# A change to a kernel

A Trainium2 kernel in raw Bass. Each change is traced through the code before it is run; then its result is given, and at the end why.

## The inputs

From the reference program:

~~~python
D_MODEL = 1024
BATCH = 1
SEQ = 2048
DEPTH = 1
DEC_BATCH = 8
DEC_SEQ = 8
PAST_LEN = 8192
PAGE_SIZE = 128
MIX_WIDTH = D_MODEL
ATT_WIDTH = MIX_WIDTH // 2
HEAD_DIM = 64
N_HEADS = ATT_WIDTH // HEAD_DIM
POOL_WIDTH = MIX_WIDTH - ATT_WIDTH
POOL_WINDOWS = (2, 4, 8, 16)
N_POOL_GROUPS = len(POOL_WINDOWS)
POOL_GROUP_DIM = POOL_WIDTH // N_POOL_GROUPS
MAX_WINDOW = max(POOL_WINDOWS)
IN_WIDTH = 3 * ATT_WIDTH + N_HEADS + POOL_WIDTH
D_FF = ((8 * D_MODEL // 3 + 127) // 128) * 128
CONV_WIDTH = 3
Q_BLOCK = 128
LN_EPS = 1e-5
ATTN_SCALE = HEAD_DIM ** -0.5
ALPHA = (2 * DEPTH) ** 0.25
BETA = (8 * DEPTH) ** -0.25
FORGET_BIAS_MIN = 3.0
FORGET_BIAS_MAX = 10.0
FORGET_W_SCALE = 0.1
NEG_INF = -1e30
kernel_name = "hymba_fox_pool_convffn_step"
~~~

The reference program's inputs, by name, type and shape:

~~~text
x_prompt: float32 [1, 2048, 1024]
x_sample: float32 [8, 8, 1024]
cache_k: float32 [1, 640, 128, 8, 64]
cache_v: float32 [1, 640, 128, 8, 64]
cache_logf: float32 [1, 640, 128, 8]
state_pool: float32 [1, 8, 15, 512]
state_conv: float32 [1, 8, 2, 5632]
page_table: int32 [8, 64]
w_in: float32 [1, 1024, 2056]
b_f: float32 [1, 8]
w_pool: float32 [1, 4, 128, 128]
pool_scale: float32 [1, 512]
w_out: float32 [1, 1024, 1024]
ln1_g: float32 [1, 1024]
ln1_b: float32 [1, 1024]
w_up: float32 [1, 1024, 5632]
b_up: float32 [1, 5632]
w_conv: float32 [1, 3, 5632]
b_conv: float32 [1, 5632]
w_down: float32 [1, 2816, 1024]
ln2_g: float32 [1, 1024]
ln2_b: float32 [1, 1024]
~~~

## The kernel

This version passes the check below. Parts that the changes do not touch are left out, as marked.

~~~python
from contextlib import ExitStack
import numpy as np
import concourse.bass as bass
from concourse import mybir
F32 = mybir.dt.float32
BF16 = mybir.dt.bfloat16
F32R = mybir.dt.float32r
I32 = mybir.dt.int32
ALU = mybir.AluOpType
ACT = mybir.ActivationFunctionType
AXX = mybir.AxisListType.X
P = 128
D = 1024
DC = D // P
SEQ = 2048
NB, NT = 8, 8
S = NB * NT
H, HD = 8, 64
AW = H * HD
AC = AW // P
PW = 512
G = 4
MAXW = 16
IW = 3 * AW + H + PW
UO = 3 * AW + H
FF = 2816
FC = FF // P
# ... lines 28 to 30 left out
TILES = SEQ // P
SCALE = HD ** -0.5
ALPHA = 2.0 ** 0.25
EPS = 1e-5
# ... lines 35 to 40 stand in the diff
    def __init__(self, nc, ctx, tag):
        self.nc, self.ctx, self.tag, self.sems = nc, ctx, tag, []
        ctx.callback(self.clear)
    def sb(self, name, shape, dt=F32):
        return self.ctx.enter_context(self.nc.sbuf_tensor(f"{self.tag}_{name}", shape, dt))
    def ps(self, name, shape, dt=F32):
        return self.ctx.enter_context(self.nc.psum_tensor(f"{self.tag}_ps_{name}", shape, dt))
    def sem(self, name):
        self.sems.append(self.nc.alloc_semaphore(name=f"{self.tag}_{name}"))
        return self.sems[-1]
# ... lines 51 to 54 left out
class Link:
    def __init__(self, eng, sem):
        self.eng, self.sem, self.base, self.n = eng, sem, 0, 0
    def __call__(self, ins):
        self.n += 1
        ins.then_inc(self.sem, 1)
        self.eng.wait_ge(self.sem, self.base + self.n)
    def enter(self, base):
        self.base, self.n = base, 0
def stage_project(nc, io, sc, persist):
    NG = 5
# ... lines 66 to 68 left out
    NT1 = TILES + 1
# ... lines 70 to 75 left out
    def evacuated(eng, groups, p_act, p_dve):
        if n_act(groups):
            eng.wait_ge(p_act, n_act(groups))
        if n_dve(groups):
            eng.wait_ge(p_dve, n_dve(groups))
    with ExitStack() as ctx:
        m = Mem(nc, ctx, "A")
        ident, fgate, uTs = persist["ident"], persist["fgate"], persist["uTs"]
        w_hi, w_lo = m.sb("w_hi", [P, DC, IW], F32R), m.sb("w_lo", [P, DC, IW], F32R)
        xin = m.sb("xin", [P, DC, P])
        x_hi, x_lo = m.sb("x_hi", [P, 2, DC, P], F32R), m.sb("x_lo", [P, 2, DC, P], F32R)
        prow = m.sb("prow", [P, 2, IW])
        early = m.sb("early", [P, 4608])
        qk = early[:, 0:2048].rearrange("p (a c t) -> p a c t", a=4, c=AC)
        vcat = early[:, 2048:3072].rearrange("p (h a d) -> p h a d", h=H, a=2)
        wout, stp = early[:, 3072:4096], early[:, 4096:4608]
        HALO = MAXW
        ut = m.sb("ut", [P, G, HALO + P])
        wa, wb = m.sb("wa", [P, G, HALO + P]), m.sb("wb", [P, G, HALO + P])
        pooled = m.sb("pooled", [P, G, P])
# ... lines 96 to 101 stand in the diff
        raw_in = [m.sem(f"raw_in{c}") for c in range(DC)]
        w_hi_done, w_lo_done = m.sem("w_hi_done"), m.sem("w_lo_done")
        x_in, st_in = m.sem("x_in"), m.sem("st_in")
        x_hi_done, x_lo_done = m.sem("x_hi_done"), m.sem("x_lo_done")
        proj, p_act, p_dve = m.sem("proj"), m.sem("p_act"), m.sem("p_dve")
        turned, hi_out, lo_out = m.sem("turned"), m.sem("hi_out"), m.sem("lo_out")
        row_stored = [m.sem("row_stored0"), m.sem("row_stored1")]
        qk_stored, v_stored, u_stored = m.sem("qk_stored"), m.sem("v_stored"), m.sem("u_stored")
        gate_kept, v_hi_done, v_cat = m.sem("gate_kept"), m.sem("v_hi_done"), m.sem("v_cat")
# ... lines 111 to 116 stand in the diff
        SPAN = 4
        RAWS, FIRST_X = 4, 4
        def raw_w(c):
            return prow[:, c % RAWS, :] if c % RAWS < 2 else early[:, (c % RAWS - 2) * IW:(c % RAWS - 1) * IW]
        def product(t, g):
            return ps_t[:, g - 2, 0:GC[g]] if t == 0 and g >= BANKS else ps_p[:, (NG * t + g) % BANKS, 0:GC[g]]
        block = ctx.enter_context(nc.Block())
        @block.sync
        def _(sp):
# ... lines 126 to 129 left out
            def load(t):
# ... lines 131 to 134 left out
                else:
                    sp.dma_start(xin[:, :, 0:S], io["xT_sample"]).then_inc(x_in, 16)
# ... lines 137 to 144 left out
            load(1)
            for c in range(RAWS, DC):
                load_w(c)
# ... lines 148 to 153 stand in the diff
                    load(t + 2)
                evacuated(sp, NG * t + 4, p_act, p_dve)
                sp.dma_start(io["k_prompt"][rows, :], row[:, AW:2 * AW]).then_inc(row_stored[t % 2], 16)
                sp.dma_start(io["v_prompt"][rows, :], row[:, 2 * AW:3 * AW]).then_inc(row_stored[t % 2], 16)
                if t == TILES - 1:
                    evacuated(sp, NG * TILES, p_act, p_dve)
                    sp.dma_start(io["pool_prompt"], row[P - (MAXW - 1):P, UO:IW]).then_inc(st_done, 16)
# ... lines 161 to 164 left out
                sp.dma_start(sc["qk"][:, :, :, rows].rearrange("a c p t -> p (a c) t"),
                             qk[:, :, :, :].rearrange("p a c t -> p (a c) t")).then_inc(qk_stored, 16)
# ... lines 167 to 171 left out
                                 wout[:, :].rearrange("p (r k) -> p r k", k=32)).then_inc(w_stored, 16)
            samp = prow[:, TILES % 2, :]
            evacuated(sp, NG * NT1, p_act, p_dve)
# ... lines 175 to 187 stand in the diff
                sp.wait_ge(done, 16 * TILES)
            sp.wait_ge(w_stored, 16 * TILES // SPAN)
        @block.tensor
        def _(pe):
            def project(t, g):
                k = NG * t + g
                if g == 0:
                    pe.wait_ge(x_lo_done, t + 1)
                if k >= BANKS:
                    old = k - BANKS
                    by_act = old % NG in BY_ACT
                    pe.wait_ge(p_act if by_act else p_dve, n_act(old + 1) if by_act else n_dve(old + 1))
                out, cols = product(t, g), slice(GO[g], GO[g] + GC[g])
# ... lines 201 to 216 left out
            def later_pages(i, t):
# ... lines 218 to 220 left out
                nc.tensor.matmul(ps_t[:, 0, 0:H], latep[:, :], lin[:, i % 2, 0:H], start=True, stop=True).then_inc(after_pe, 1)
# ... lines 222 to 253 left out
        def row_free(eng, t):
            if t == 0 or t == 1:
                eng.wait_ge(w_lo_done, DC - RAWS + 1 + t)
            else:
                eng.wait_ge(row_stored[t % 2], 32 * (t // 2))
                eng.wait_ge(v_cat, t - 1)
                eng.wait_ge(turned, t - 1)
        @block.scalar
        def _(act):
            def x_out(t):
                act.wait_ge(x_in, 16 * (t + 1))
                if t >= 2:
                    act.wait_ge(proj, NG * (t - 1))
                nc.scalar.copy(x_hi[:, t % 2, :, :], xin[:, :, :]).then_inc(x_hi_done, 1)
            def out(t, g):
# ... lines 269 to 272 left out
                nc.scalar.copy(prow[:, t % 2, GO[g]:GO[g] + GC[g]], product(t, g)).then_inc(p_act, 1)
            def turned_out(t):
# ... lines 275 to 278 left out
                for j in range(2):
                    nc.scalar.copy(qk[:, 2 * j, :, :].rearrange("p c t -> p (c t)").bitcast(F32R), ps_t[:, j, :])
                nc.scalar.copy(ut[:, :, HALO:], ps_t[:, 2, :].rearrange("p (c t) -> p c t", c=G)).then_inc(hi_out, 1)
# ... lines 282 to 287 left out
            for t in range(NT1):
                for g in range(NG):
                    if g in BY_ACT:
                        out(t, g)
                    if g == 0 and t:
# ... lines 293 to 298 stand in the diff
                dve.wait_ge(x_hi_done, t + 1)
                nc.vector.tensor_tensor(x_lo[:, t % 2, :, :], xin[:, :, :], x_hi[:, t % 2, :, :].bitcast(F32),
                                        ALU.subtract).then_inc(x_lo_done, 1)
            def out(t, g):
                k = NG * t + g
# ... lines 304 to 306 left out
                nc.vector.tensor_copy(prow[:, t % 2, GO[g]:GO[g] + GC[g]], product(t, g)).then_inc(p_dve, 1)
            def turned_rest(t):
                dve.wait_ge(hi_out, t + 1)
                for j in range(2):
                    last = nc.vector.tensor_tensor(qk[:, 2 * j + 1, :, :].rearrange("p c t -> p (c t)").bitcast(F32R),
                                                   ps_t[:, j, :], qk[:, 2 * j, :, :].rearrange("p c t -> p (c t)"),
# ... lines 313 to 315 left out
            def cached_forget(t, g):
                i, k = t // SPAN, NG * (t % SPAN) + g
                cur = lin[:, i % 2, :]
                n = PAGE * H
# ... lines 320 to 328 left out
                if k == 9:
                    dve.wait_ge(after_pe, i + 1)
                    nc.vector.tensor_scalar(after[:, :], ps_t[:, 0, 0:H], 1.0 / SCALE, None, ALU.mult).then_inc(after_read, 1)
# ... lines 332 to 341 left out
            def window_sums(t):
# ... lines 343 to 346 left out
                for k in range(G):
                    sh, lo = 1 << k, 2 * (1 << k) - 1
                    dst = wa if k % 2 == 0 else wb
                    link(nc.vector.tensor_tensor(dst[:, k:, lo:n], src[:, k:, lo:n], src[:, k:, lo - sh:n - sh], ALU.add))
                    src = dst
                if t == 0:
                    dve.wait_ge(cnt_in, 16)
                    for g in range(G):
                        dst = wa if g % 2 == 0 else wb
# ... lines 356 to 359 left out
                for g in range(G):
                    dst = wa if g % 2 == 0 else wb
# ... lines 362 to 374 left out
            for t in range(NT1):
                for g in range(NG):
# ... lines 377 to 380 left out
                    if g == 2 and 0 < t < NT1 - 1:
# ... lines 382 to 388 left out
            for g in range(G):
                nc.vector.tensor_copy(full[:, g, :, MAXW - 1:MAXW - 1 + NT],
                                      ps_t[:, 1, g * S:(g + 1) * S].rearrange("p (b t) -> p b t", b=NB))
                nc.vector.tensor_copy(full[:, g, :, 0:MAXW - 1],
                                      ps_t[:, 2, g * P:g * P + NB * (MAXW - 1)]
                                      .rearrange("p (b t) -> p b t", b=NB)).then_inc(tail_copied, 1)
        @block.gpsimd
        def _(pool):
            def gather(i):
                if i >= 2:
# ... lines 399 to 404 stand in the diff
            for t in range(TILES):
                if t in (SPAN, 2 * SPAN):
                    gather(t // SPAN + 1)
                evacuated(pool, NG * t + 4, p_act, p_dve)
                row = prow[:, t % 2, :]
                nc.gpsimd.tensor_copy(fgate[:, t, :], row[:, 3 * AW:UO]).then_inc(gate_kept, 1)
                if t:
                    pool.wait_ge(v_stored, 16 * t)
                v = row[:, 2 * AW:3 * AW].rearrange("p (h d) -> p h d", h=H)
# ... lines 414 to 416 left out
            evacuated(pool, NG * TILES + 4, p_act, p_dve)
            nc.gpsimd.tensor_copy(fgate[0:S, TILES, :], prow[0:S, TILES % 2, 3 * AW:UO])
def log1p_terms(nc, link, t, w, w2, acc):
# ... lines 420 to 422 left out
    link(nc.vector.tensor_tensor(w2, w, w, ALU.mult))
    link(nc.vector.tensor_scalar(acc, w2, 1.0 / 17, 1.0 / 15, ALU.mult, ALU.add))
    for n in (13, 11, 9, 7, 5, 3, 1):
# ... lines 426 to 441 stand in the diff
        fgate, uTs, identb, q2, k2 = (persist[n] for n in ("fgate", "uTs", "identb", "q2", "k2"))
        NF = (TILES + 1) * H
        f = fgate[:, :, :].rearrange("p t h -> p (t h)")
        bias = persist["bias"]
        mag, ex, w, w2, lp = (m.sb(n, [P, NF]) for n in ("mag", "ex", "w", "w2", "lp"))
        lf = f
        upto = m.sb("upto", [P, P])
        before = m.sb("before", [P, P])
        uptos = m.sb("uptos", [S, S])
        ones = m.sb("ones", [P, P])
        pooled = m.sb("pooled", [P, G, S])
# ... lines 453 to 455 left out
        wp, wpT = m.sb("wp", [P, G, P]), m.sb("wpT", [P, G, P])
        w_out = m.sb("w_out", [P, G, D])
        fold = persist["att"][:, 8:16, :].rearrange("p (g a) c -> p g (a c)", g=G)
        psc = m.sb("psc", [P, G])
        sa, sb_ = m.sb("sa", [P, NB, MAXW - 1 + NT]), m.sb("sb", [P, NB, MAXW - 1 + NT])
        q4 = m.sb("q4", [P, 2, AW])
        qT = m.sb("qT", [P, 2, 16, 32])
        qseq = persist["att"][:, 6:8, :].rearrange("p a (s f q) -> p (a s) f q", s=NB // 2, f=16)
        ks = m.sb("ks", [32, 2, AW])
        kT = m.sb("kT", [32, 2, 16, 32])
        ncs, ncT = m.sb("ncs", [32, 2, 32]), m.sb("ncT", [32, 2, 32])
        sel = m.sb("sel", [32, 2, P])
        nmask, rowmask = m.sb("nmask", [P, 32], BF16), m.sb("rowmask", [P, NB])
# ... lines 469 to 471 left out
        ps_w = m.ps("w", [P, G, P])
# ... lines 473 to 476 left out
        wo_in = [m.sem(f"wo_in{g}") for g in range(G)]
        fold_done, fold_out = m.sem("fold_done"), m.sem("fold_out")
        z_ready, ex_ready = m.sem("z_ready"), m.sem("ex_ready")
        lf_ready = m.sem("lf_ready")
        tot_ready, tot_out = m.sem("tot_ready"), m.sem("tot_out")
        c_ready, cs_ready = m.sem("c_ready"), m.sem("cs_ready")
        pooled_ready, stored, fold_stored = m.sem("pooled_ready"), m.sem("stored"), persist["fold_stored"]
# ... lines 484 to 490 stand in the diff
        def _(sp):
            sp.dma_start(upto[:, :], io["c_upto"]).then_inc(consts, 16)
# ... lines 493 to 514 stand in the diff
            link = Link(dve, chain)
            nc.vector.memset(ones[:, :], 1.0)
            nc.vector.memset(ncs[:, :, :], 0.0).then_inc(zero, 1)
            link(nc.vector.memset(fgate[S:P, TILES, :], 0.0))
            link(nc.vector.tensor_tensor(fgate[:, :, :], fgate[:, :, :],
                                         bias.unsqueeze(1).to_broadcast([P, TILES + 1, H]), ALU.add))
            link(nc.vector.tensor_scalar(mag[:, :], f, -1.0, None, ALU.mult))
            nc.vector.tensor_tensor(mag[:, :], mag[:, :], f, ALU.max).then_inc(z_ready, 1)
            dve.wait_ge(ex_ready, 1)
            log1p_terms(nc, link, ex[:, :], w[:, :], w2[:, :], lp[:, :])
# ... lines 525 to 533 left out
            for g in range(2):
                last = nc.vector.tensor_scalar(ncs[:, g, 0:H], ps_s[32 * g:32 * g + 32, P:P + H], -1.0 / SCALE, None, ALU.mult)
# ... lines 536 to 543 left out
            dve.wait_ge(ks_in, 16)
            nc.vector.transpose(kT[:, :, :, :], ks[:, :, :].rearrange("p g (f t) -> p g f t", t=32))
            nc.vector.transpose(ncT[:, :, :], ncs[:, :, :]).then_inc(kT_ready, 1)
            for g in range(G):
                srcs = uTs[:, g, :, :]
                for k in range(g + 1):
# ... lines 550 to 552 left out
                    link(nc.vector.tensor_tensor(dsts[:, :, lo:], srcs[:, :, lo:],
                                                 srcs[:, :, lo - sh:MAXW - 1 + NT - sh], ALU.add))
                    srcs = dsts[:, :, :]
                nc.vector.scalar_tensor_tensor(
                    pooled[:, g, :].rearrange("p (b t) -> p b t", b=NB), srcs[:, :, MAXW - 1:],
                    0.5 ** (g + 1), uTs[:, g, :, MAXW - 1:], ALU.mult, ALU.subtract).then_inc(pooled_ready, 1)
                dve.wait_ge(pooled_ready, g + 1)
            dve.wait_ge(cin, 48)
            dve.wait_ge(n_done, 1)
            for s in range(NB):
                nc.vector.tensor_scalar(persist["snew"][:, s, :, :], ps_n[:, s // 4, :, :], rowmask[:, s:s + 1], None, ALU.add)
        @block.scalar
# ... lines 565 to 575 stand in the diff
                last = nc.scalar.activation(wpT[:, g, :], ps_w[:, g, :], ACT.Copy, scale=psc[:, g:g + 1])
            last.then_inc(wp_scaled, 1)
            def queries():
# ... lines 579 to 584 left out
                act.dma_start(sc["qseq"].rearrange("s p c -> p s c"), qseq[:, :, :, :].rearrange("p s f q -> p s (f q)"))\
                    .then_inc(q_stored, 16)
            for g in range(G):
                act.wait_ge(fold_done, g + 1)
                for half in range(2):
                    nc.scalar.copy(fold[:, g, half * 512:(half + 1) * 512], ps_f[:, g % 2, half, :]).then_inc(fold_out, 1)
# ... lines 591 to 593 left out
        def _(pe):
            def folded(g):
                pe.wait_ge(wp_scaled, 1)
                pe.wait_ge(wo_in[g], 16)
                if g >= 2:
                    pe.wait_ge(fold_out, 2 * g - 2)
# ... lines 600 to 610 left out
            nc.tensor.matmul(ps_s[:, 0:P], lf[:, 0:P], ones[:, :], start=True, stop=True).then_inc(tot_ready, 1)
            pe.wait_ge(tot_out, 1)
            nc.tensor.matmul(ps_s[0:S, P:P + H], uptos[:, :], lf[0:S, P:NF], start=True, stop=True)
            nc.tensor.matmul(ps_c[:, 0:P], lf[:, 0:P], upto[:, :], start=True, stop=False)
            nc.tensor.matmul(ps_c[:, 0:P], before[:, :], tot[:, :], start=False, stop=True).then_inc(c_ready, 1)
            def new_keys():
                pe.wait_ge(cin, 48)
                pe.wait_ge(qT_ready, 1)
                pe.wait_ge(kT_ready, 1)
                for g in range(2):
                    for st in range(2):
                        out = ps_n[:, g, st, :]
                        nc.tensor.matmul(out, sel[:, st, :], ncT[:, g, :], start=True, stop=False, skip_group_check=True)
                        nc.tensor.matmul(out, identb[:, :], nmask[:, :], start=False, stop=False, skip_group_check=True)
# ... lines 625 to 630 left out
            folded(1)
            folded(2)
            folded(3)
# ... lines 634 to 642 stand in the diff
    steps = [4 * g + 4 for _, g in groups]
    first_t = [sum(steps[:n]) for n in range(NGR + 1)]
    NTR = first_t[NGR]
# ... lines 646 to 648 left out
    SBANKS, TBANKS = 3, 4
# ... lines 650 to 708 left out
    with ExitStack() as ctx:
        m = Mem(nc, ctx, "C")
        ident, causal, identb, att = persist["ident"], persist["causal"], persist["identb"], persist["att"]
        qs, ks, q2, k2, head_in = (persist[n] for n in ("qs", "ks", "q2", "k2", "head_in"))
# ... lines 713 to 716 left out
        both = m.sb("both", [P, HD])
# ... lines 718 to 730 left out
        def _(sp):
            sp.dma_start(both[0:HD, :], io["c_ident"][0:HD, 0:HD]).then_inc(c_in, 16)
            sp.dma_start(both[HD:P, :], io["c_ident"][0:HD, 0:HD]).then_inc(c_in, 16)
            lf = persist["fgate"]
            sp.dma_start(io["logf_prompt"].rearrange("(t p) h -> p t h", p=P), lf[:, 0:TILES, :]).then_inc(logf_out, 16)
            sp.dma_start(io["logf_sample"], lf[0:S, TILES, :]).then_inc(logf_out, 16)
            for h in range(H):
                par = h % 2
# ... lines 739 to 746 stand in the diff
            sp.dma_start(persist["raw"][1][:, :], io["w_out"][0, 0:P, :]).then_inc(persist["w0_in"], 16)
            sp.wait_ge(logf_out, 32)
        @block.tensor
        def _(pe):
# ... lines 751 to 758 stand in the diff
                if p >= SBANKS:
                    pe.wait_ge(s_copied, p - SBANKS + 1)
                out, keys = ps_s[:, p % SBANKS, 0:w], slice(o, o + w)
                diagonal = keys.stop == (q + 1) * P
                nc.tensor.matmul(out, qs[:, par, cols], ks[:, par, keys], start=True, stop=False, skip_group_check=True)
                last = nc.tensor.matmul(out, q2[:, par, cols], k2[:, par, keys], start=False, stop=not diagonal,
# ... lines 765 to 817 left out
        def _(dve):
# ... lines 819 to 839 left out
            def normalise(n):
# ... lines 841 to 849 left out
                if n == 1:
                    dve.wait_ge(persist["q_stored"], 16)
                if n == 2:
                    dve.wait_ge(persist["fold_stored"], 16 * G)
                nc.vector.tensor_tensor(att[:, 4 * g:4 * g + 4, h * HD:(h + 1) * HD],
                                        ps_t[:, nat_tick[n] % TBANKS, 0:4 * HD].rearrange("p (r d) -> p r d", r=4),
                                        rec[:, n % 4, :].unsqueeze(2).to_broadcast([P, 4, HD]), ALU.mult).then_inc(t_free, 1)
# ... lines 857 to 903 left out
class Norm:
# ... lines 905 to 912 left out
    def vector(self, dve, link, r, n, k, rows):
# ... lines 914 to 920 left out
        nc.vector.tensor_scalar(var, mv[0:rows, k, 1:2], EPS, None, ALU.add).then_inc(self.var_ready, 1)
# ... lines 922 to 929 left out
        nc.vector.scalar_tensor_tensor(r, r, inv, self.shift[0:rows, :], ALU.mult, ALU.add).then_inc(self.gained, 1)
# ... lines 931 to 936 left out
def stage_mix_prompt(nc, io, sc, persist):
    FIRST = TB // P
    def puts(n):
        return 16 * n + 16 * max(0, n - FIRST // 2)
    with ExitStack() as ctx:
# ... lines 942 to 973 left out
        def _(sp):
            def load(t):
                par = t % 2
                if t >= 2:
                    sp.wait_ge(p_lo, t - 1)
                sp.dma_start(pin[:, par, :, :], sc["poolT"][t]).then_inc(p_in[par], 16)
                if t >= 2:
                    sp.wait_ge(y_read, t - 1)
                sp.dma_start(xin[:, par, :], io["x_prompt"][0, t * P:(t + 1) * P, :]).then_inc(x_in[par], 16)
# ... lines 983 to 997 left out
        def _(pe):
# ... lines 999 to 1004 left out
            def normed_transposes(t):
                pe.wait_ge(norm.gained, t + 1)
                if t:
                    pe.wait_ge(rT_copied, t)
                    pe.wait_ge(x_split, min(t, FIRST))
# ... lines 1010 to 1044 left out
        def _(act):
# ... lines 1046 to 1048 left out
            def att_high(t):
# ... lines 1050 to 1052 left out
                nc.scalar.copy(e_hi[:, t % 2, 0:AC, :].rearrange("p c t -> p (c t)"), ps_a[:, t % 2, :]).then_inc(a_hi, 1)
            def pool_high(t):
# ... lines 1055 to 1057 left out
                nc.scalar.copy(e_hi[:, t % 2, AC:DC, :], pin[:, t % 2, :, :]).then_inc(p_hi, 1)
            def finish(t):
                par = t % 2
                act.wait_ge(rT_done, t + 1)
                if t >= 2:
                    act.wait_ge(stored[par], puts(t // 2))
# ... lines 1064 to 1067 left out
                act.dma_start(sc["x1"][t * P:(t + 1) * P, :], r[:, par, :]).then_inc(stored[par], 16)
# ... lines 1069 to 1071 left out
                act.dma_start(sc["x1T"][t], rT[:, par, :, :]).then_inc(stored[par], 16)
# ... lines 1073 to 1085 left out
            for par in range(2):
                act.wait_ge(stored[par], puts(TILES // 2))
        @block.vector
        def _(dve):
# ... lines 1090 to 1107 left out
            for t in range(TILES):
                par = t % 2
# ... lines 1110 to 1112 left out
                dve.wait_ge(x_in[par], 16 * (t // 2) + 16)
                if t >= 2:
                    dve.wait_ge(stored[par], puts(t // 2))
# ... lines 1116 to 1174 left out
def stage_ffn_decode(nc, io, sc, persist):
    N, TPB, RAW, UN, PARTS = TB, TB // P, 3, NPG // 4, NPG // 4 + 1
# ... lines 1177 to 1179 left out
    LATE = FC - TPB
# ... lines 1181 to 1212 left out
    with ExitStack() as ctx:
# ... lines 1214 to 1229 left out
        rows = [r[:, :, :], g[:, LATE:FC, :]]
# ... lines 1231 to 1237 left out
        qs, qbd, forget = persist["q_seq"], m.sb("qbd", [P, 16, 32]), m.sb("forget", [P, 2, 2, P])
# ... lines 1239 to 1250 left out
        coef_in, x_in, r_in, cin, ids_in = (
            m.sem(n) for n in ("coef_in", "x_in", "r_in", "cin", "ids_in"))
# ... lines 1253 to 1293 left out
        def _(sp):
            def load_w(unit):
# ... lines 1296 to 1298 left out
                dst = raw[unit % RAW][:, :]
                if i < 2 * FC:
                    src = up_weights(io, i)
                else:
# ... lines 1303 to 1305 left out
                    dst = dst.rearrange("p (a c) -> p a c", a=2)
                sp.dma_start(dst, src).then_inc(raw_in[unit % RAW], 16)
# ... lines 1308 to 1311 left out
            def load_r(b, w):
                src = sc["x1"][TB * b:TB * (b + 1), w * 512:(w + 1) * 512].rearrange("(t p) c -> p t c", p=P)
                if w == 0:
                    sp.wait_ge(stored, 16 * 2 * TPB * b)
                    sp.dma_start(rows[0], src).then_inc(r_in, 16)
                else:
                    sp.wait_ge(g_lo_done, SWEEPS * FC * b + FC + TPB)
                    sp.dma_start(rows[1], src).then_inc(r_late_in, 16)
# ... lines 1320 to 1322 left out
            for dst, name in ((lsel[:, :, :], "c_lsel"), (osel[:, :, :], "c_osel")):
                sp.dma_start(dst, io[name]).then_inc(cin, 16)
            sp.dma_start(gain[:, :], io["ln2_g"].partition_broadcast(P).rearrange("p a d -> p (a d)")).then_inc(norm.rows_in, 16)
            sp.dma_start(shift[:, :], io["ln2_b"].partition_broadcast(P).rearrange("p a d -> p (a d)")).then_inc(norm.rows_in, 16)
            for q in range(NQ):
# ... lines 1328 to 1330 left out
                if b == BLOCKS - 1 and not is_up(q) and down(q) == MIX_LOAD_AT:
                    sp.wait_ge(w_used, HB * b + UPH)
                    sp.dma_start(rs, io["x_sample"].rearrange("b t d -> (b t) d")).then_inc(mix_in, 16)
                    sp.dma_start(pool_s, sc["poolT"][TILES, :, :, 0:S]).then_inc(mix_in, 16)
                    for row, name in ((gain1, "ln1_g"), (shift1, "ln1_b")):
                        sp.dma_start(row, io[name].partition_broadcast(S).rearrange("p a d -> p (a d)")).then_inc(mix_in, 16)
# ... lines 1337 to 1366 left out
        def _(pe):
# ... lines 1368 to 1383 left out
            def down_half(q, b, k):
# ... lines 1385 to 1387 left out
                for i in range(TPB):
                    if pos == 0 and G:
                        pe.wait_ge(y_read, TPB * (G - 1) + i + 1)
# ... lines 1391 to 1403 left out
            def qk(s, u):
# ... lines 1405 to 1481 left out
            for q in range(NQ):
# ... lines 1483 to 1489 left out
                if q == 0:
                    pe.wait_ge(cin, 32)
# ... lines 1492 to 1510 left out
        def _(act):
# ... lines 1512 to 1529 left out
            def up_done(q, b, f, gv):
# ... lines 1531 to 1543 left out
                nc.scalar.activation(cv[:, gv, :], h[:, gv, 0:N], ACT.Identity, bias=coef[:, f, gv, 4:5],
                                     scale=coef[:, f, gv, 1:2]).then_inc(tap0, 1)
# ... lines 1546 to 1560 left out
            def exp_new(s):
# ... lines 1562 to 1565 left out
                for st in range(2):
                    last = nc.scalar.activation(enew[:, st, :], logits[:, st, NPG * 32:], ACT.Exp, bias=nbias[:, st:st + 1],
                                                scale=SCALE, accum_out=sums[:, st, 0:1])
# ... lines 1569 to 1573 left out
            for q in range(NQ):
# ... lines 1575 to 1596 left out
                if q == ROW_AT[0]:
                    act.wait_ge(mix_used, DC // 2)
                    nc.scalar.copy(odd_sum, ps_u[S:2 * S, :, :].rearrange("p a c -> p (a c)")).then_inc(odd_ready, 1)
                if q == ROW_AT[1]:
                    act.wait_ge(var_s_ready, 1)
                    nc.scalar.activation(norm.root[0:S, 0:1], norm.var[0:S, 0:1], ACT.Sqrt).then_inc(root_s_ready, 1)
# ... lines 1603 to 1605 left out
        def _(dve):
# ... lines 1607 to 1694 left out
            def between(s, x):
                if x == 1:
# ... lines 1697 to 1706 left out
                    if s < NB:
# ... lines 1708 to 1712 left out
                        nc.vector.tensor_copy(mxe[0:2, :].rearrange("s (h b q) -> s h b q", h=4, b=4),
                                              mxb[:, :].rearrange("s (h q) -> s h q", h=4).unsqueeze(2)
                                              .to_broadcast([2, 4, 4, NT])).then_inc(mxe_ready, 1)
# ... lines 1716 to 1742 left out
            for q in range(NQ):
# ... lines 1744 to 1799 left out
                if q == ROW_AT[1]:
# ... lines 1801 to 1804 left out
                    nc.vector.tensor_scalar(norm.var[0:S, 0:1], mv_s[0:S, 1:2], EPS, None, ALU.add).then_inc(var_s_ready, 1)
# ... lines 1806 to 1816 left out
        def _(pool):
# ... lines 1818 to 1835 left out
            def load_q(s):
                if s:
                    pool.wait_ge(q_ready, s)
                pool.dma_start(qs[:, :, :], sc["qseq"][s].rearrange("p (f q) -> p f q", f=16)).then_inc(q_in, 16)
# ... lines 1840 to 1862 left out
            def finish(b, k):
                n = TPB * b + k
                pool.wait_ge(norm.gained, n + 1)
                for w in range(SWEEPS):
                    pool.dma_start(io["y_prompt"][n * P:(n + 1) * P, w * 512:(w + 1) * 512], rows[w][:, k, :]).then_inc(stored, 16)
# ... lines 1868 to 1906 left out
def stage_sample(nc, io, sc, persist):
    N, T, RAW, CV, UNIT = S, NT, 16, 4, 2048
# ... lines 1909 to 1914 left out
    with ExitStack() as ctx:
# ... lines 1916 to 1918 left out
        rows = [persist["r_first"], persist["g"][:, FC - TB // P:FC, :]]
# ... lines 1920 to 1943 left out
        def _(pool):
            for k in range(TB // P):
                t = TILES - TB // P + k
                pool.wait_ge(rows_done, k + 1)
                for w in range(2):
                    pool.dma_start(io["y_prompt"][t * P:(t + 1) * P, w * 512:(w + 1) * 512], rows[w][:, k, :]).then_inc(y_out, 16)
            pool.wait_ge(y_out, 16 * 2 * (TB // P))
        @block.sync
        def _(sp):
            def load_w(n):
                if n >= RAW:
                    sp.wait_ge(used, used_by(n - RAW))
                dst = raw_unit(n)
                if n < FIRST_DOWN:
                    src = io["w_up_t"][n].rearrange("p g c k -> p (g c k)")
                else:
                    k = n - FIRST_DOWN
                    src, dst = io["w_down"][0, k * 2 * P:(k + 1) * 2 * P, :], dst.rearrange("p (c d) -> p c d", c=2)
                    src = src.rearrange("(c p) d -> p c d", p=P)
                sp.dma_start(dst, src).then_inc(raw_in[n % RAW], 16)
# ... lines 1964 to 1973 left out
        def _(pe):
            def arrived(n):
# ... lines 1976 to 2013 left out
        def _(act):
# ... lines 2015 to 2030 left out
            def first_tap(j):
# ... lines 2032 to 2034 left out
                for i in range(2):
                    for gv in range(2):
                        f = 2 * j + i
                        last = nc.scalar.activation(cv[:, j % CV, i, gv, :].rearrange("p (s t) -> p s t", s=NB),
                                                    h[:, f, gv, :, 0:T], ACT.Identity, bias=coef[:, f, gv, 4:5],
                                                    scale=coef[:, f, gv, 1:2])
# ... lines 2041 to 2067 left out
        def _(dve):
# ... lines 2069 to 2080 left out
            def conv(j):
                dve.wait_ge(tap0, j + 1)
                for tap in range(1, 3):
                    for i in range(2):
                        for gv in range(2):
                            f = 2 * j + i
                            src = h[:, f, gv, :, tap:tap + T]
                            dst = cv[:, j % CV, i, gv, :].rearrange("p (s t) -> p s t", s=NB)
# ... lines 2089 to 2178 left out
def build(nc, io, sc):
    with ExitStack() as outer:
        m = Mem(nc, outer, "all")
        masks = m.sb("masks", [P, P])
        persist = {"ident": m.sb("ident", [P, P]), "identb": masks[:, 0:P // 2].bitcast(BF16),
                   "causal": masks[:, P // 2:P].bitcast(BF16), "q_seq": masks[:, :].rearrange("p (f q) -> p f q", q=NT)}
# ... lines 2185 to 2189 left out
        persist["fgate"] = late[:, 768:904].rearrange("p (t h) -> p t h", h=H)
# ... lines 2191 to 2200 left out
        with ExitStack() as kept:
# ... lines 2202 to 2204 left out
            persist["raw"] = [km.sb(f"raw{i}", [P, D]) for i in range(2)]
            persist["raw_in"] = [km.sem(f"raw_in{i}") for i in range(2)]
            persist["w0_in"] = km.sem("w0_in")
            with ExitStack() as ctx:
                hm = Mem(nc, ctx, "H")
                persist["qs"], persist["ks"] = hm.sb("qs", [P, 2, SEQ], F32R), hm.sb("ks", [P, 2, SEQ], F32R)
                persist["q2"], persist["k2"] = (
# ... lines 2212 to 2217 stand in the diff
                stage_attention(nc, io, sc, persist)
                stage_mix_prompt(nc, io, sc, persist)
            def over_x(name, at, shape, dt=F32):
                return nc.alloc_sbuf_tensor_at("X_" + name, shape, dt, offset=x_at + 4 * at)
            persist["odd_sum"] = over_x("odd_sum", 3584, [S, D])
            persist["gain1"], persist["shift1"] = over_x("gain1", 1024, [S, D]), over_x("shift1", 2048, [S, D])
            persist["pool_s"] = over_x("pool_s", 3072, [P, G, S])
            persist["xs_all"], persist["rs"] = over_x("xs_all", 4608, [P, DC, S]), over_x("rs", 5120, [S, D])
            persist["gs"] = over_x("gs", 0, [P, FC, S])
# ... lines 2227 to 2232 left out
            persist["gain2"], persist["shift2"] = nm.sb("gain2", [P, D]), nm.sb("shift2", [P, D])
# ... lines 2234 to 2240 left out
            persist["lent"] = [over_x("lent0", 0, [P, D]), over_x("lent1", 6144, [P, D]), over_x("lent2", 7168, [P, D])]
            persist["lent"] += [over_dec(f"lent{3 + k}", k * D, [P, D]) for k in range(5)]
# ... lines 2243 to 2245 left out
            persist["s_cv"] = over_g("s_cv", 8192, [P, 4, 2, 2, S])
            persist["s_raw_in"] = [nm.sem(f"s_raw_in{i}") for i in range(12)]
            stage_ffn_decode(nc, io, sc, persist)
            stage_sample(nc, io, sc, persist)
OUTPUTS = {"y_prompt": (SEQ, D), "y_sample": (S, D), "k_prompt": (SEQ, AW), "v_prompt": (SEQ, AW),
# ... lines 2251 to 2257 stand in the diff
    import concourse.bacc as bacc
    from concourse.bass_utils import run_bass_kernel_spmd
    a = {name: np.asarray(x) for name, x in inputs.items()}
    arrays = {name: a[name] for name in ("x_prompt", "x_sample", "state_pool", "w_in", "b_f", "w_pool", "w_out",
                                         "ln1_g", "ln1_b", "w_down", "ln2_g", "ln2_b")}
    arrays["xT_prompt"] = a["x_prompt"][0].reshape(TILES, P, DC, P).transpose(0, 3, 2, 1)
    arrays["xT_sample"] = a["x_sample"].reshape(S, DC, P).transpose(2, 1, 0)
    arrays["pool_scale_t"] = a["pool_scale"][0].reshape(G, P).T
    arrays["cache_k"] = a["cache_k"][0].reshape(NPOOL, PAGE, AW)
    arrays["cache_v"] = a["cache_v"][0].reshape(NPOOL, PAGE, AW)
    arrays["cache_logf"] = a["cache_logf"][0].reshape(NPOOL, PAGE * H)
# ... lines 2269 to 2274 left out
    io = {name: nc.dram_tensor(name, x.shape, mybir.dt.from_np(x.dtype), kind="ExternalInput").ap()
          for name, x in arrays.items()}
    io.update({name: nc.dram_tensor(name, shape, F32, kind="ExternalOutput").ap() for name, shape in OUTPUTS.items()})
    sc = {name: nc.dram_tensor("sc_" + name, shape, F32, kind="Internal").ap() for name, shape in SCRATCH.items()}
# ... lines 2279 to 2288 left out
~~~

## The check

Each version is built for the chip and then run in the instruction-level simulator with its race detector on. The run must end, and the outputs must be finite and agree with the reference within bounds. A version can fail by a data race, a semaphore race, a deadlock, NaN or inf, wrong values, a read of memory that it has not written, or a refusal by the build. The simulator fills memory that was never written with NaN and refuses most reads of bytes that still belong to an earlier tile. The race detector takes semaphore waits and drains, with what follows from them, as order. Queue order serves between TensorE's matmuls and transposes, except in the row-tile case below; on another engine it does not order a compute instruction's write after an earlier compute instruction's read, whatever the distance. It also counts as data races, when nothing orders them, two engines on one PSUM bank and 32-partition quadrant, reads included; two matmuls from different row tiles of one tiling mode into one bank and quadrant; and two Pool instructions in which different Q7 cores both read or both write the same 16 partitions, the cores being counted from each operand's start partition. A wait on an engine's compute instruction covers its earlier compute instructions. Most reads of SBUF or PSUM bytes last written under another tensor's name are refused, padding included.

## Change 1, to the kernel above

~~~diff
--- before.py
+++ after.py
@@ -35,6 +35,7 @@
 NEG = -1e30
 LEAST = -3e38
 TB = 512
+FIRST = 4 * P
 BLOCKS = SEQ // TB
 ds = bass.ds
 class Mem:
@@ -96,6 +97,7 @@
         cnt = m.sb("cnt", [P, G, MAXW])
         lin = m.sb("lin", [P, 2, PAGE * H])
         latep, ids, after = m.sb("latep", [P, P]), m.sb("ids", [P, 4], I32), m.sb("after", [P, H])
+        one = m.sb("one", [2, P], F32R)
         ps_p = m.ps("p", [P, BANKS, 512])
         ps_t = m.ps("t", [P, 3, 512])
         i_in = m.sem("i_in")
@@ -111,6 +113,7 @@
         tail, tail_copied, st_done = m.sem("tail"), m.sem("tail_copied"), m.sem("st_done")
         pages_in, chain, bias_in = m.sem("pages_in"), m.sem("chain"), m.sem("bias_in")
         l_in = [m.sem("l_in0"), m.sem("l_in1")]
+        one_set = m.sem("one_set")
         l_summed, after_pe, after_read, w_ready, w_stored = (
             m.sem(n) for n in ("l_summed", "after_pe", "after_read", "w_ready", "w_stored"))
         cnt_in, sums, ut_read, pooled_ready = m.sem("cnt_in"), m.sem("sums"), m.sem("ut_read"), m.sem("pooled_ready")
@@ -148,6 +151,10 @@
             sp.wait_ge(w_lo_done, DC)
             sp.dma_start(stp[0:NB * (MAXW - 1), :],
                          io["state_pool"].rearrange("a b w c -> (a b w) c")).then_inc(st_in, 16)
+            sp.wait_ge(one_set, 1)
+            sp.dma_start(sc["ones"], one[:, :].bitcast(F32)).then_inc(st_done, 16)
+            sp.dma_start(io["pool_sample"][:, 0:MAXW - 1 - NT, :],
+                         io["state_pool"][0, :, NT:MAXW - 1, :]).then_inc(st_done, 16)
             for t in range(TILES):
                 row, rows = prow[:, t % 2, :], slice(t * P, (t + 1) * P)
                 if t + 2 < NT1:
@@ -175,13 +182,11 @@
             sp.dma_start(io["k_sample"], samp[0:S, AW:2 * AW]).then_inc(st_done, 16)
             sp.dma_start(io["v_sample"], samp[0:S, 2 * AW:3 * AW]).then_inc(st_done, 16)
             sp.dma_start(sc["q_s"], samp[0:S, 0:AW]).then_inc(st_done, 16)
-            sp.dma_start(io["pool_sample"][:, 0:MAXW - 1 - NT, :],
-                         io["state_pool"][0, :, NT:MAXW - 1, :]).then_inc(st_done, 16)
-            for b in range(NB):
+            for b in range(NB // 2):
                 sp.dma_start(io["pool_sample"][b, MAXW - 1 - NT:MAXW - 1, :],
                              samp[b * NT:(b + 1) * NT, UO:IW]).then_inc(st_done, 16)
             sp.wait_ge(bias_in, 16)
-            sp.wait_ge(st_done, 16 * (5 + NB))
+            sp.wait_ge(st_done, 16 * (6 + NB))
             for par in range(2):
                 sp.wait_ge(row_stored[par], 16 * TILES)
             for done in (qk_stored, v_stored, u_stored):
@@ -293,6 +298,11 @@
                         turned_out(t - 1)
                     if g == 2 and 0 < t < NT1 - 1:
                         x_out(t + 1)
+            samp = prow[:, TILES % 2, :]
+            evacuated(act, NG * NT1, p_act, p_dve)
+            for b in range(NB // 2, NB):
+                act.dma_start(io["pool_sample"][b, MAXW - 1 - NT:MAXW - 1, :],
+                              samp[b * NT:(b + 1) * NT, UO:IW]).then_inc(st_done, 16)
         @block.vector
         def _(dve):
             def x_rest(t):
@@ -399,6 +409,7 @@
                     pool.wait_ge(w_ready, i - 1)
                 pool.indirect_dma_start(lin[:, i % 2, :], None, io["cache_logf"],
                                         bass.IndirectOffsetOnAxis(ap=ids[:, i:i + 1], axis=0)).then_inc(l_in[i % 2], 16)
+            nc.gpsimd.memset(one[:, :].bitcast(F32), 1.0).then_inc(one_set, 1)
             pool.wait_ge(pages_in, 32)
             gather(0)
             gather(1)
@@ -426,16 +437,16 @@
         link(nc.vector.tensor_tensor(acc, acc, w2, ALU.mult))
         link(nc.vector.tensor_scalar(acc, acc, 1.0 / n, None, ALU.add))
     link(nc.vector.scalar_tensor_tensor(acc, acc, 2.0, w, ALU.mult, ALU.mult))
-def load_head(sp, sc, persist, h):
-    qs, ks, q2, k2, head_in = (persist[n] for n in ("qs", "ks", "q2", "k2", "head_in"))
+def load_head(eng, sc, persist, h, keys, arrived):
+    qs, ks, q2, k2 = (persist[n] for n in ("qs", "ks", "q2", "k2"))
     par, c, rows = h % 2, h // 2, slice((h % 2) * HD, (h % 2 + 1) * HD)
-    for dst, a in ((qs[0:HD, par, :], 0), (qs[HD:P, par, :], 1), (ks[0:HD, par, :], 2),
-                   (ks[HD:P, par, :], 2), (q2[0:HD, par, :], 0), (k2[0:HD, par, :], 3)):
-        sp.dma_start(dst.bitcast(F32), sc["qk"][a, c, rows, :]).then_inc(head_in[par], 16)
-def load_forget(sp, sc, persist, h):
-    q2, k2, head_in, par = persist["q2"], persist["k2"], persist["head_in"], h % 2
-    sp.dma_start(q2[HD:HD + 2, par, :].bitcast(F32), sc["aug"][h, 0:2, :]).then_inc(head_in[par], 16)
-    sp.dma_start(k2[HD + 2:HD + 4, par, :].bitcast(F32), sc["aug"][h, 2:4, :]).then_inc(head_in[par], 16)
+    for dst, a in ((qs[0:HD, par, keys], 0), (qs[HD:P, par, keys], 1), (ks[0:HD, par, keys], 2),
+                   (ks[HD:P, par, keys], 2), (q2[0:HD, par, keys], 0), (k2[0:HD, par, keys], 3)):
+        eng.dma_start(dst.bitcast(F32), sc["qk"][a, c, rows, keys]).then_inc(arrived, 16)
+def load_forget(sp, sc, persist, h, arrived):
+    q2, k2, par = persist["q2"], persist["k2"], h % 2
+    sp.dma_start(q2[HD:HD + 2, par, :].bitcast(F32), sc["aug"][h, 0:2, :]).then_inc(arrived, 16)
+    sp.dma_start(k2[HD + 2:HD + 4, par, :].bitcast(F32), sc["aug"][h, 2:4, :]).then_inc(arrived, 16)
 def stage_gates_pool(nc, io, sc, persist):
     with ExitStack() as ctx:
         m = Mem(nc, ctx, "B")
@@ -484,7 +495,7 @@
         chain = m.sem("chain")
         cin, qin, ks_in, zero = (m.sem(n) for n in ("cin", "qin", "ks_in", "zero"))
         qT_ready, kT_ready, n_done, qseq_ready = (m.sem(n) for n in ("qT_ready", "kT_ready", "n_done", "qseq_ready"))
-        ones_set, aug_stored, q_stored = m.sem("ones_set"), m.sem("aug_stored"), persist["q_stored"]
+        aug_stored, q_stored = m.sem("aug_stored"), persist["q_stored"]
         block = ctx.enter_context(nc.Block())
         NCONST = 4
         @block.sync
@@ -493,22 +504,18 @@
             sp.dma_start(before[:, :], io["c_before"]).then_inc(consts, 16)
             sp.dma_start(uptos[:, :], io["c_uptos"]).then_inc(consts, 16)
             sp.dma_start(persist["causal"], io["c_causal"]).then_inc(consts, 16)
+            for dst, name in ((sel[:, :, :], "c_seln"), (nmask[:, :], "c_nmask"), (rowmask[:, :], "c_rowmask")):
+                sp.dma_start(dst, io[name]).then_inc(cin, 16)
+            sp.dma_start(ks[:, :, :], io["k_sample"].rearrange("(g r) c -> r g c", g=2)).then_inc(ks_in, 16)
             for b in range(4):
                 sp.dma_start(q4[b * 32:(b + 1) * 32, :, :], sc["q_s"].rearrange("(g r) c -> r g c", g=2)).then_inc(qin, 16)
-            sp.dma_start(ks[:, :, :], io["k_sample"].rearrange("(g r) c -> r g c", g=2)).then_inc(ks_in, 16)
-            for dst, name in ((sel[:, :, :], "c_seln"), (nmask[:, :], "c_nmask"), (rowmask[:, :], "c_rowmask")):
-                sp.dma_start(dst, io[name]).then_inc(cin, 16)
             sp.wait_ge(ch_ready, 4)
             for k in range(4):
                 sp.dma_start(sc["aug"][:, k, :].rearrange("h (t p) -> t h p", p=P), ch[:, k, :]).then_inc(aug_stored, 16)
             sp.wait_ge(aug_stored, 64)
-            sp.wait_ge(ones_set, 2)
-            load_forget(sp, sc, persist, 0)
+            load_forget(sp, sc, persist, 0, persist["first_in"])
             sp.wait_ge(pooled_ready, G)
             sp.dma_start(sc["poolT"][TILES, :, :, 0:S], pooled[:, :, :]).then_inc(stored, 16)
-            for g in range(G):
-                sp.wait_ge(fold_out, 2 * g + 2)
-                sp.dma_start(sc["wfold"][g], fold[:, g, :]).then_inc(fold_stored, 16)
             sp.wait_ge(stored, 16)
         @block.vector
         def _(dve):
@@ -565,11 +572,10 @@
         def _(act):
             act.dma_start(wp[:, :, :], io["w_pool"][0].rearrange("g c e -> c g e")).then_inc(wp_in, 16)
             act.dma_start(psc[:, :], io["pool_scale_t"]).then_inc(wp_in, 16)
+            act.wait_ge(z_ready, 1)
+            nc.scalar.activation(ex[:, :], mag[:, :], ACT.Exp, scale=-1.0).then_inc(ex_ready, 1)
             for g in range(G):
                 act.dma_start(w_out[:, g, :], io["w_out"][0, AW + g * P:AW + (g + 1) * P, :]).then_inc(wo_in[g], 16)
-            load_head(act, sc, persist, 0)
-            act.wait_ge(z_ready, 1)
-            nc.scalar.activation(ex[:, :], mag[:, :], ACT.Exp, scale=-1.0).then_inc(ex_ready, 1)
             act.wait_ge(wp_in, 32)
             act.wait_ge(wp_turned, 1)
             for g in range(G):
@@ -634,9 +640,14 @@
             new_keys()
         @block.gpsimd
         def _(pool):
-            nc.gpsimd.memset(q2[HD:, :, :].bitcast(F32), 1.0).then_inc(ones_set, 1)
-            pool.wait_ge(ones_set, 1)
-            nc.gpsimd.memset(k2[HD:, :, :].bitcast(F32), 1.0).then_inc(ones_set, 1)
+            load_head(pool, sc, persist, 0, slice(0, FIRST), persist["first_in"])
+            for dst in (q2[HD + 2:HD + 4, :, :], k2[HD:HD + 2, :, :]):
+                pool.dma_start(dst.bitcast(F32).rearrange("p a (k t) -> p (a k) t", t=P),
+                               sc["ones"].unsqueeze(1).to_broadcast([2, 2 * TILES, P])).then_inc(persist["ones_in"], 16)
+            load_head(pool, sc, persist, 0, slice(FIRST, SEQ), persist["head_in"][0])
+            for g in range(G):
+                pool.wait_ge(fold_out, 2 * g + 2)
+                pool.dma_start(sc["wfold"][g], fold[:, g, :]).then_inc(fold_stored, 16)
 def stage_attention(nc, io, sc, persist):
     groups = [(h, g) for h in range(H) for g in (range(4) if h % 2 == 0 else reversed(range(4)))]
     NGR = len(groups)
@@ -739,8 +750,8 @@
                 if h >= 2:
                     sp.wait_ge(s_done, piece_of[4 * (h - 1), 0])
                 if h >= 1:
-                    load_head(sp, sc, persist, h)
-                    load_forget(sp, sc, persist, h)
+                    load_head(sp, sc, persist, h, slice(0, SEQ), head_in[par])
+                    load_forget(sp, sc, persist, h, head_in[par])
                 if h >= 2:
                     sp.wait_ge(pv_done, first_t[4 * (h - 1)])
                 sp.dma_start(v[:, par, :, :].bitcast(F32), sc["v"][h]).then_inc(v_in[par], 16)
@@ -751,8 +762,13 @@
             def logits(n, r, j):
                 h, g = groups[n]
                 par, q = h % 2, 4 * g + r
-                if n % 4 == 0 and r == 0:
-                    pe.wait_ge(head_in[par], 128 * (h // 2 + 1))
+                if n == 0 and r == 0:
+                    pe.wait_ge(persist["ones_in"], 32)
+                    pe.wait_ge(persist["first_in"], 128)
+                if n == 1 and r == 0:
+                    pe.wait_ge(head_in[0], 96)
+                if h and n % 4 == 0 and r == 0:
+                    pe.wait_ge(head_in[par], 128 * (h // 2 + 1) - (0 if par else 32))
                 cols = slice(q * P, (q + 1) * P)
                 o, w = pieces(n, r)[j]
                 p = piece_of[n, r] + j
@@ -2212,6 +2228,7 @@
                     persist[n][0:HD + 4, :, :].rearrange("p c t -> p (c t)").rearrange("p (a s) -> p a s", a=2)
                     for n in ("x_hi", "x_lo"))
                 persist["head_in"] = [hm.sem("head_in0"), hm.sem("head_in1")]
+                persist["first_in"], persist["ones_in"] = hm.sem("first_in"), hm.sem("ones_in")
                 persist["att"] = Mem(nc, ctx, "CD").sb("att", [P, TILES, AW])
                 persist["fold_stored"], persist["q_stored"] = hm.sem("fold_stored"), hm.sem("q_stored")
                 stage_gates_pool(nc, io, sc, persist)
@@ -2251,7 +2268,7 @@
            "logf_prompt": (SEQ, H), "pool_prompt": (MAXW - 1, PW), "conv_prompt": (P, FC, 2, 2),
            "k_sample": (S, AW), "v_sample": (S, AW), "logf_sample": (S, H),
            "pool_sample": (NB, MAXW - 1, PW), "conv_sample": (P, FC, 2, NB, 2)}
-SCRATCH = {"qk": (4, AC, P, SEQ), "v": (H, P, TILES, P), "wfold": (G, P, D), "q_s": (S, AW), "aug": (H, 4, SEQ),
+SCRATCH = {"qk": (4, AC, P, SEQ), "v": (H, P, TILES, P), "wfold": (G, P, D), "q_s": (S, AW), "aug": (H, 4, SEQ), "ones": (2, P),
            "poolT": (TILES + 1, P, G, P), "x1": (SEQ, D), "x1T": (TILES, P, DC, P),
            "qseq": (NB, P, 16 * NT), "wT": (NB // 2, 32, P, 32)}
 def kernel(**inputs):
~~~

### Trace

1. Diff in order.
 - Global `FIRST = 4 * P` = 512.
 - Stage A adds the tensor `one` [2,128] and the semaphore `one_set`.
 - Stage A SP stores `one` to `sc["ones"]`, and issues the old-state half of `pool_sample` earlier. Both count on `st_done`.
 - The eight new-row stores of `pool_sample` are split: SP takes b=0..3, ACT takes b=4..7. The final wait becomes 16*(6+NB).
 - Pool memsets `one`.
 - `load_head` takes an engine, a key slice and a semaphore; `load_forget` takes a semaphore.
 - Stage B drops `ones_set` and its memsets, reorders SP and ACT, writes the ones rows by Pool DMAs instead, and moves head 0's `load_head` and the `wfold` stores to Pool.
 - Stage C changes its load calls and PE waits.
 - `first_in`, `ones_in` and scratch `ones` are created.

2. `FIRST`: does a local name collide? `stage_mix_prompt` has its own `FIRST = TB // P`, which shadows the global there. `stage_gates_pool` takes 512 from the module. No conflict shows.

3. Space in stage A, since it is large. In bytes per partition: `w_hi`+`w_lo` 2*8*2056*4 = 131584; `xin` 4096; `x_hi`+`x_lo` 16384; `prow` 16448; `early` 18432; `ut`,`wa`,`wb` 6912; `pooled` 2048; `cnt` 256; `lin` 8192; `latep` 512; `ids` 16; `after` 32. Sum 204912. `masks` and `ident` add 1024, giving 205936. `late` reaches at least column 904, so 3616 more, giving 209552. `one` adds 512, giving 210064. The Trainium skill gives about 208 KiB usable, 212992. About 2.9 KB remain before the outer tensors in left-out lines. The total cannot be finished, but printed sizes fit.

4. `one` writer and reader. `nc.gpsimd.memset(one[:, :].bitcast(F32), 1.0).then_inc(one_set, 1)` writes all 2x128 elements, in SBUF and legal for Pool. SP does `wait_ge(one_set, 1)` before its DMA. Could this cycle? The memset is Pool's first printed act before `pages_in`, with no wait of its own, so SP passes.

5. `st_done`. Increments: ones 1, old state 1, `pool_prompt` 1, `k_sample`, `v_sample`, `q_s` 3, SP rows 4, ACT rows 4: 14 in all. The wait is 16*(6+8) = 224 = 14*16. Can a different subset meet it? No, the total is exactly all of them. Before the change it was 1+3+1+8 = 13 = 5+NB, which agrees. No earlier wait on it is printed.

6. ACT's row stores. ACT first runs `evacuated(act, NG * NT1, ...)`, covering all 85 products on both semaphores, so the `samp` rows written by ACT and DVE have landed, including ACT's own. Rows b*8..b*8+7 for b=4..7 are 32..63, within S=64. Destinations are 7:15 of each b; the old-state DMA writes 0:7 of each b. Disjoint. Does DVE need ACT afterwards? ACT's loop work, `turned_out(15)` included, is already issued, so no cycle appears. SP's full wait keeps `prow` alive until those reads finish.

7. Stage B Pool: `load_head(pool, ..., slice(0, FIRST), first_in)` issues six DMAs of 64 rows x 512 columns. `sc["qk"]` is complete since stage A SP waits on `qk_stored`. Plain DMAs from GpSimd are legal, and source and destination are both F32, so no cast. Rows 0:64 of `q2` and `k2` and all of `qs` and `ks` get these columns at parity 0. The second call fills 512:2048 on `head_in[0]`.

8. Ones rows. `q2[66:68]` and `k2[64:66]`, shape [2,2,2048], become [2,32,128]; the source [2,128] broadcasts to [2,32,128]. The inner step is 1, the repeat step is 128, and parity step 2048 = 16*128, so `(a k)` merges. The repeated source is allowed by the Trainium skill's DMA page, which forbids only repeated destinations. `sc["ones"]` was complete by `st_done`.

9. Does every one of the 68 partitions get written? `q2`: 0..63 head, 64..65 aug, 66..67 ones. `k2`: 0..63 head, 64..65 ones, 66..67 aug. This is what memset followed by `load_forget` produced. Is there a write overlap now that memset order is gone? Ones and aug rows are disjoint in each tensor, so the missing `ones_set` wait orders nothing necessary. Parity 1 ones also do not touch the rows that head 1's loads write.

10. PE waits. At n=0: `ones_in` 32 = two DMAs; `first_in` 128 = six from Pool plus two from SP, the whole total. Does group (0,0) stay below column 512? q is 0..3, query columns end at 512, and causal key pieces end at (q+1)*128, at most 512. Aug rows are loaded over the full length. Good. At n=1, `head_in[0]` 96 = six DMAs.

11. Later heads. Head 1: parity 1, 128*(0+1) = 128. Head 2: 256-32 = 224 = 96+128. Head 3: 256. Head 4: 384-32 = 352 = 96+256. Head 6: 512-32 = 480 = 96+384. Head 7: 512. All totals match.

12. Could head 2's increments satisfy the wait for 96? SP issues them after `s_done >= piece_of[4, 0]`, a count of head 0 pieces, which PE finishes only after its n=1 wait. That same chain orders head 2's writes after the Pool DMAs' writes and PE's reads. Closed.

13. Fold stores on Pool: `fold_out` reaches 2 per g, the wait is 2g+2, so g=3 waits for 8, the total. Pool's queue before it contains only unblocked DMAs. `fold` lives in `att[8:16]`; DVE waits `fold_stored` 64 at n=2, the group of tiles 8..11. The skipped wait at stage end was absent before too, and `fold_out` itself is drained by Pool's wait before the block ends.

14. ACT reorder: `z_ready` now precedes the `w_out` loads. DVE's route to `z_ready` is memsets and vector work on `fgate`, without PE or `wo_in`. No cycle. `ex` is written once, then read after `ex_ready`. SP's reordered loads (`cin` 48, `ks_in` 16, `qin`) keep counts and separate semaphores.

15. Names: `ones_set` no longer occurs in the printed code. Stage C still unpacks `head_in` and has `par` defined. The new semaphores are made before `stage_gates_pool`.

16. Weighing: the riskiest new access is PE's first logits on a partially loaded head 0, closed by `first_in` 128 with `ones_in` 32 and then `head_in[0]` 96. The remaining doubt is stage A's space and left-out lines. The forecast is that the version passes.

Verdict before the run: it passes the check (chance of passing: 84 in 100).

### Result

The version failed with a semaphore race.

~~~text
SemaphoreRace: SP (I-3827) increments semaphore 106:H_first_in from 96 to 112 and is not ordered after Pool (I-4087)'s wait for it >= 96, which can be met by Pool (I-4052) (incremented it to 16), Pool (I-4053) (incremented it to 32), Pool (I-4054) (incremented it to 48), Pool (I-4055) (incremented it to 64), Pool (I-4056) (incremented it to 80), Pool (I-4057) (incremented it to 96) and also by Pool (I-4053) (incremented it to 32), Pool (I-4054) (incremented it to 48), Pool (I-4055) (incremented it to 64), Pool (I-4056) (incremented it to 80), Pool (I-4057) (incremented it to 96) and this update: on hardware the wait may pass after either.
~~~

## Trying a fix

The message has Pool waiting for `H_first_in` >= 96 at I-4087 while SP's I-3827 raises it from 96 to 112. Pool's I-4052 to I-4057 are the six DMAs of `load_head(pool, ..., slice(0, FIRST), ...)`, 6 * 16 = 96. No printed Pool line has that wait; its value is exactly Pool's own total and it comes after those DMAs, so it is likely the block's closing wait for Pool's DMAs. The change gave `load_forget(sp, ..., 0, persist["first_in"])` the same semaphore in the same block. Nothing orders SP's two increments after Pool's six or after that wait, so five Pool DMAs plus one of SP's could meet 96. Step 10 counted only PE's 128. A repair must give SP's two DMAs their own semaphore. `ones_in`, `fold_stored` and, in this block, `head_in[0]` get increments from Pool alone.

~~~diff
--- before.py
+++ after.py
@@ -514,5 +514,5 @@
                 sp.dma_start(sc["aug"][:, k, :].rearrange("h (t p) -> t h p", p=P), ch[:, k, :]).then_inc(aug_stored, 16)
             sp.wait_ge(aug_stored, 64)
-            load_forget(sp, sc, persist, 0, persist["first_in"])
+            load_forget(sp, sc, persist, 0, persist["forget_in"])
             sp.wait_ge(pooled_ready, G)
             sp.dma_start(sc["poolT"][TILES, :, :, 0:S], pooled[:, :, :]).then_inc(stored, 16)
@@ -765,5 +765,6 @@
                 if n == 0 and r == 0:
                     pe.wait_ge(persist["ones_in"], 32)
-                    pe.wait_ge(persist["first_in"], 128)
+                    pe.wait_ge(persist["first_in"], 96)
+                    pe.wait_ge(persist["forget_in"], 32)
                 if n == 1 and r == 0:
                     pe.wait_ge(head_in[0], 96)
@@ -2230,4 +2231,5 @@
                 persist["head_in"] = [hm.sem("head_in0"), hm.sem("head_in1")]
                 persist["first_in"], persist["ones_in"] = hm.sem("first_in"), hm.sem("ones_in")
+                persist["forget_in"] = hm.sem("forget_in")
                 persist["att"] = Mem(nc, ctx, "CD").sb("att", [P, TILES, AW])
                 persist["fold_stored"], persist["q_stored"] = hm.sem("fold_stored"), hm.sem("q_stored")
~~~

`first_in` now ends at 96, raised by Pool alone, and `forget_in` at 32, raised by SP alone, so each wait takes its whole total. PE still waits for all eight loads and the two ones DMAs before its first logits. One more semaphore is used; the message numbers `first_in` 106, well below 256. `head_in[0]` gets SP's increments only in stage C, after the Pool block has ended. What remains is a later fault that this one hid. Chance of passing: 85 in 100.

The patched version stopped with an error in the simulator.

~~~text
RuntimeError: Attempt to update semaphore #104 H_head_in0 but it's being used by a software dma
~~~

### A second try, on top of the first

The first fault is gone: no race on `first_in` is reported, and another one that it hid now shows. The simulator refuses an update of `H_head_in0` because a software DMA uses that semaphore. The six DMAs of `load_head(pool, ..., slice(FIRST, SEQ), persist["head_in"][0])` come from Pool, whose descriptors are made in software. In stage C, SP raises the same semaphore for heads 2, 4 and 6 through `head_in[par]`, eight DMAs each. Being in a later block orders the two but does not make the sharing legal; the first forecast missed that. The change set this off by moving head 0's loads to Pool. A repair must leave `head_in[0]` to SP alone and give Pool's second part its own semaphore, with 128 per even head from head 2 on. `first_in`, `ones_in` and `fold_stored` now have Pool alone.

~~~diff
--- before.py
+++ after.py
@@ -645,5 +645,5 @@
                 pool.dma_start(dst.bitcast(F32).rearrange("p a (k t) -> p (a k) t", t=P),
                                sc["ones"].unsqueeze(1).to_broadcast([2, 2 * TILES, P])).then_inc(persist["ones_in"], 16)
-            load_head(pool, sc, persist, 0, slice(FIRST, SEQ), persist["head_in"][0])
+            load_head(pool, sc, persist, 0, slice(FIRST, SEQ), persist["rest_in"])
             for g in range(G):
                 pool.wait_ge(fold_out, 2 * g + 2)
@@ -768,7 +768,7 @@
                     pe.wait_ge(persist["forget_in"], 32)
                 if n == 1 and r == 0:
-                    pe.wait_ge(head_in[0], 96)
+                    pe.wait_ge(persist["rest_in"], 96)
                 if h and n % 4 == 0 and r == 0:
-                    pe.wait_ge(head_in[par], 128 * (h // 2 + 1) - (0 if par else 32))
+                    pe.wait_ge(head_in[par], 128 * ((h + 1) // 2))
                 cols = slice(q * P, (q + 1) * P)
                 o, w = pieces(n, r)[j]
@@ -2231,5 +2231,5 @@
                 persist["head_in"] = [hm.sem("head_in0"), hm.sem("head_in1")]
                 persist["first_in"], persist["ones_in"] = hm.sem("first_in"), hm.sem("ones_in")
-                persist["forget_in"] = hm.sem("forget_in")
+                persist["forget_in"], persist["rest_in"] = hm.sem("forget_in"), hm.sem("rest_in")
                 persist["att"] = Mem(nc, ctx, "CD").sb("att", [P, TILES, AW])
                 persist["fold_stored"], persist["q_stored"] = hm.sem("fold_stored"), hm.sem("q_stored")
~~~

The counts follow SP's loads: heads 1 and 2 wait for 128, 3 and 4 for 256, 5 and 6 for 384, head 7 for 512. Pool's six DMAs make `rest_in` 96, which PE takes at n=1 before any key beyond column 512. SP still issues head 2's loads behind `s_done`, hence after that wait. The patch adds one semaphore. The remaining risk is a data fault further on, since the last run stopped in the simulator before the end. Chance of passing: 87 in 100.

The patched version passed the check.

The run confirms the count 128 * ((h + 1) // 2) and the separate semaphores; it does not show where the wait for 96 comes from, which the first try took to be likely the block's closing wait, and the patched version was not run on a chip. The patch cures both faults, makes PE wait for no DMA that it did not await already, and gives up no part of the change.

## Why change 1 failed

Two rules decide the case. The first is the race message's own: "on hardware the wait may pass after either". A wait for one engine's share of a semaphore is ambiguous when another engine's increments can fill its count and are ordered after neither that wait nor the increments it counted.

The second comes from the simulator's error: a semaphore that a software DMA uses may not be updated by SP's DMAs. A later block, and counts that add up to the right totals, do not lift it. The error names no instruction: that the update was SP's in stage C is read from the printed code and agrees with the pass, and whether a chip would go wrong by it is not shown.

Before the change, ACT and SP shared `head_in[0]` for head 0. Neither issues software DMAs, and the printed wait on that share was PE's for the whole 128, so neither rule applied.

In the failing version PE's own wait on `first_in` was for the whole total, so the logits had their data. The Trainium skill's page on DMA warns that increments of DMAs in flight on one semaphore can fill each other's count. What Pool's early pass would expose is not printed, so harm on a chip is unclear and not run.

The trace in hindsight. Step 10 is where the first fault was passed over: "`first_in` 128 = six from Pool plus two from SP, the whole total". The sum is right for PE, but it was assumed that PE's is the only wait on `first_in` and that a correct total suffices. Step 5 did ask whether another subset could meet the wait on `st_done`; steps 7 and 10 never asked it of `first_in`.

Steps 11 and 12 passed over the second fault. Their totals and their order for `head_in[0]` hold, but they did not ask which kind of DMA raises it. Step 7 called plain DMAs from GpSimd legal and checked the dtype, not what SP later does to their semaphore.

Step 16 took PE's first logits, whose data was in fact waited for, as the riskiest access and closed it on PE's totals alone; neither message is about that access. Step 5's sharing of `st_done` between SP and ACT stays in the patched version, whose printed wait is for the whole total of 224, so sharing between those two engines is not what the check refuses.

To carry over. When a change moves some of a semaphore's DMAs to another engine, count each engine's share as well as the total: a wait for one share, even one that no printed line writes, can be met by the other engine's unordered increments. When the new engine is Pool, give its DMAs a semaphore that no other engine's DMAs raise, in later blocks too.
